# Reordering of the prologue (x loads, layer-norm statistics, first weight maxima), the projection/transposition interleave, the attention sigmoids and the group-0 feed-forward copies

A Trainium2 kernel in raw Bass, reviewed for correctness before it was run.

## The reference

~~~python
import math
import jax, jax.numpy as jnp
from jax import lax
import numpy as np
D_MODEL = 1024
BATCH = 1
SEQ = 2048
DEPTH = 1
DEC_BATCH = 1
DEC_SEQ = 32
PAST_LEN = 512
CHUNK = 64
MIX_WIDTH = D_MODEL
POOL_WIDTH = MIX_WIDTH // 2
POOL_WINDOWS = (2, 4, 8, 16)
POOL_GROUPS = len(POOL_WINDOWS)
POOL_GROUP_WIDTH = POOL_WIDTH // POOL_GROUPS
POOL_HIST = max(POOL_WINDOWS) - 1
SB_WIDTH = MIX_WIDTH - POOL_WIDTH
SB_HEAD_DIM = 64
SB_HEADS = SB_WIDTH // SB_HEAD_DIM
SB_SCALE = 1.0 / math.sqrt(SB_HEAD_DIM)
QBLOCK = 128
D_FF = int(math.ceil(8 * D_MODEL / 3 / 256)) * 256
DEEPNORM_ALPHA = (2 * DEPTH) ** 0.25
DEEPNORM_BETA = (8 * DEPTH) ** -0.25
LN_EPS = 1e-5
kernel_name = "pool_stickbreak_hybrid_stream_step"
def layer_norm(x, gain=None, bias=None):
    xf = x.astype(jnp.float32)
    mu = jnp.mean(xf, axis=-1, keepdims=True)
    xc = xf - mu
    var = jnp.mean(xc * xc, axis=-1, keepdims=True)
    y = xc * lax.rsqrt(var + LN_EPS)
    if gain is not None:
        y = y * gain.astype(jnp.float32) + bias.astype(jnp.float32)
    return y
def multiscale_pool(u_ext, n_hist, w_pool_l, scale_l):
    b, l, c = u_ext.shape
    t = l - n_hist
    uf = u_ext.astype(jnp.float32)
    cs = jnp.concatenate([jnp.zeros((b, 1, c), jnp.float32), jnp.cumsum(uf, axis=1)], axis=1)
    end = n_hist + 1 + jnp.arange(t)
    cs_end = cs[:, n_hist + 1:]
    cur = uf[:, n_hist:]
    groups = []
    for g, w in enumerate(POOL_WINDOWS):
        sl = slice(g * POOL_GROUP_WIDTH, (g + 1) * POOL_GROUP_WIDTH)
        start = jnp.maximum(end - w, 0)
        count = (end - start).astype(jnp.float32)[None, :, None]
        win_sum = cs_end[..., sl] - jnp.take(cs[..., sl], start, axis=1)
        groups.append(win_sum / count - cur[..., sl])
    pooled = jnp.stack(groups, axis=2)
    mixed = jnp.einsum("btgc,gcd->btgd", pooled, w_pool_l.astype(jnp.float32)).reshape(b, t, c)
    return mixed * scale_l.astype(jnp.float32)
def stick_breaking_block(q_blk, q_pos, k, v, k_pos):
    z = jnp.einsum("bqhd,bkhd->bhqk", q_blk.astype(jnp.float32), k.astype(jnp.float32)) * SB_SCALE
    mask = k_pos[None, :] < q_pos[:, None]
    log_1mb = jnp.where(mask, jax.nn.log_sigmoid(-z), 0.0)
    log_a = jax.nn.log_sigmoid(z) + lax.cumsum(log_1mb, axis=3, reverse=True) - log_1mb
    a = jnp.where(mask, jnp.exp(log_a), 0.0)
    return jnp.einsum("bhqk,bkhd->bqhd", a, v.astype(jnp.float32))
def stick_breaking_prompt(q, k, v):
    b, s, h, d = q.shape
    nb = s // QBLOCK
    qb = q.reshape(b, nb, QBLOCK, h, d).transpose(1, 0, 2, 3, 4)
    k_pos = jnp.arange(s)
    def one_block(args):
        blk, i = args
        q_pos = i * QBLOCK + jnp.arange(QBLOCK)
        return stick_breaking_block(blk, q_pos, k, v, k_pos)
    out = lax.map(one_block, (qb, jnp.arange(nb)))
    return out.transpose(1, 0, 2, 3, 4).reshape(b, s, h, d)
def stick_breaking_sample(q, k_all, v_all, n_past):
    t = q.shape[1]
    k_pos = jnp.arange(k_all.shape[1])
    q_pos = n_past + jnp.arange(t)
    return stick_breaking_block(q, q_pos, k_all, v_all, k_pos)
def token_mixers(h, w_in_l, w_pool_l, pool_scale_l, hist):
    b, t, _ = h.shape
    proj = h @ w_in_l
    u = proj[..., :POOL_WIDTH]
    o = POOL_WIDTH
    q = proj[..., o:o + SB_WIDTH].reshape(b, t, SB_HEADS, SB_HEAD_DIM)
    k = proj[..., o + SB_WIDTH:o + 2 * SB_WIDTH].reshape(b, t, SB_HEADS, SB_HEAD_DIM)
    v = proj[..., o + 2 * SB_WIDTH:o + 3 * SB_WIDTH].reshape(b, t, SB_HEADS, SB_HEAD_DIM)
    if hist is None:
        u_ext, n_hist = u, 0
        sb = stick_breaking_prompt(q, k, v)
    else:
        cache_k_l, cache_v_l, pool_l = hist
        u_ext, n_hist = jnp.concatenate([pool_l, u], axis=1), POOL_HIST
        sb = stick_breaking_sample(q, jnp.concatenate([cache_k_l, k], axis=1),
                                   jnp.concatenate([cache_v_l, v], axis=1), cache_k_l.shape[1])
    pool_out = multiscale_pool(u_ext, n_hist, w_pool_l, pool_scale_l)
    mixed = jnp.concatenate([pool_out, sb.reshape(b, t, SB_WIDTH)], axis=-1).astype(h.dtype)
    return mixed, k, v, u_ext[:, -POOL_HIST:]
def run_trunk(x, c, hist, w_ada, b_ada, w_in, w_pool, pool_scale, w_o,
              ln1_g, ln1_b, w_gu, w_down, ln2_g, ln2_b):
    dt = x.dtype
    ks, vs, ps = [], [], []
    cond = jax.nn.silu(c)
    for l in range(DEPTH):
        mod = (cond @ w_ada[l] + b_ada[l]).astype(jnp.float32)[:, None, :]
        sh1, sc1, g1, sh2, sc2, g2 = jnp.split(mod, 6, axis=-1)
        h = (layer_norm(x) * (1.0 + sc1) + sh1).astype(dt)
        layer_hist = None if hist is None else (hist[0][l], hist[1][l], hist[2][l])
        mixed, k, v, pool_state = token_mixers(h, w_in[l], w_pool[l], pool_scale[l], layer_hist)
        mix_out = (mixed @ w_o[l]).astype(jnp.float32)
        x = layer_norm(DEEPNORM_ALPHA * x.astype(jnp.float32) + g1 * mix_out, ln1_g[l], ln1_b[l]).astype(dt)
        h = (layer_norm(x) * (1.0 + sc2) + sh2).astype(dt)
        gu = h @ w_gu[l]
        ff = ((jax.nn.silu(gu[..., :D_FF]) * gu[..., D_FF:]) @ w_down[l]).astype(jnp.float32)
        x = layer_norm(DEEPNORM_ALPHA * x.astype(jnp.float32) + g2 * ff, ln2_g[l], ln2_b[l]).astype(dt)
        ks.append(k)
        vs.append(v)
        ps.append(pool_state)
    return x, jnp.stack(ks), jnp.stack(vs), jnp.stack(ps)
def setup_inputs(seed: int = 0) -> dict:
    key = jax.random.key(seed)
    kk = jax.random.split(key, 20)
    f32 = jnp.float32
    nrm = lambda k, shape: jax.random.normal(k, shape, f32)
    v_col = jnp.concatenate([jnp.ones((POOL_WIDTH + 2 * SB_WIDTH,), f32),
                             jnp.full((SB_WIDTH,), DEEPNORM_BETA, f32)])
    return {
        "x_prompt": nrm(kk[0], (BATCH, SEQ, D_MODEL)),
        "x_sample": nrm(kk[1], (DEC_BATCH, DEC_SEQ, D_MODEL)),
        "cache_k": nrm(kk[2], (DEPTH, DEC_BATCH, PAST_LEN, SB_HEADS, SB_HEAD_DIM)),
        "cache_v": DEEPNORM_BETA * nrm(kk[3], (DEPTH, DEC_BATCH, PAST_LEN, SB_HEADS, SB_HEAD_DIM)),
        "state_pool": nrm(kk[4], (DEPTH, DEC_BATCH, POOL_HIST, POOL_WIDTH)),
        "c_prompt": nrm(kk[5], (BATCH, D_MODEL)),
        "c_sample": nrm(kk[6], (DEC_BATCH, D_MODEL)),
        "w_ada": 0.5 * D_MODEL ** -0.5 * nrm(kk[7], (DEPTH, D_MODEL, 6 * D_MODEL)),
        "b_ada": 0.02 * nrm(kk[8], (DEPTH, 6 * D_MODEL)),
        "w_in": D_MODEL ** -0.5 * nrm(kk[9], (DEPTH, D_MODEL, POOL_WIDTH + 3 * SB_WIDTH)) * v_col,
        "w_pool": POOL_GROUP_WIDTH ** -0.5 * nrm(kk[10], (DEPTH, POOL_GROUPS, POOL_GROUP_WIDTH, POOL_GROUP_WIDTH)),
        "pool_scale": 1.0 + 0.1 * nrm(kk[11], (DEPTH, POOL_WIDTH)),
        "w_o": DEEPNORM_BETA * MIX_WIDTH ** -0.5 * nrm(kk[12], (DEPTH, MIX_WIDTH, D_MODEL)),
        "ln1_g": 1.0 + 0.02 * nrm(kk[13], (DEPTH, D_MODEL)),
        "ln1_b": 0.02 * nrm(kk[14], (DEPTH, D_MODEL)),
        "w_gu": D_MODEL ** -0.5 * nrm(kk[15], (DEPTH, D_MODEL, 2 * D_FF)),
        "w_down": DEEPNORM_BETA * D_FF ** -0.5 * nrm(kk[16], (DEPTH, D_FF, D_MODEL)),
        "ln2_g": 1.0 + 0.02 * nrm(kk[17], (DEPTH, D_MODEL)),
        "ln2_b": 0.02 * nrm(kk[18], (DEPTH, D_MODEL)),
    }
def reference(x_prompt, x_sample, cache_k, cache_v, state_pool, c_prompt, c_sample,
              w_ada, b_ada, w_in, w_pool, pool_scale, w_o, ln1_g, ln1_b,
              w_gu, w_down, ln2_g, ln2_b):
    y_prompt, new_k_prompt, new_v_prompt, new_pool_prompt = run_trunk(
        x_prompt, c_prompt, None, w_ada, b_ada, w_in, w_pool, pool_scale, w_o,
        ln1_g, ln1_b, w_gu, w_down, ln2_g, ln2_b)
    y_sample, new_k_sample, new_v_sample, new_pool_sample = run_trunk(
        x_sample, c_sample, (cache_k, cache_v, state_pool), w_ada, b_ada, w_in, w_pool, pool_scale, w_o,
        ln1_g, ln1_b, w_gu, w_down, ln2_g, ln2_b)
    return (y_prompt, y_sample, new_k_prompt, new_v_prompt, new_pool_prompt,
            new_k_sample, new_v_sample, new_pool_sample)
_drawn_inputs = setup_inputs
def setup_inputs(seed=0):
    import zlib
    import numpy as np
    out = dict(_drawn_inputs(seed))
    spreads = {}
    factors = {'cache_k': 8.0,
     'cache_v': 7.297,
     'state_pool': 4.718,
     'pool_scale': 5.304,
     'ln1_g': 20.531,
     'ln1_b': 21.55,
     'ln2_g': 23.292,
     'ln2_b': 23.719,
     'w_gu': 3.612,
     'w_down': 3.615}
    for name, (base, spread) in spreads.items():
        noise = np.random.default_rng([zlib.crc32(name.encode()), seed]).standard_normal(out[name].shape)
        drawn = base * np.exp(spread * noise) if base else spread * noise
        out[name] = __import__('jax').numpy.asarray(drawn.astype(out[name].dtype))
    for name, factor in factors.items():
        out[name] = (out[name] * factor).astype(out[name].dtype)
    return out
~~~

## The kernel before

This version passed the check below.

Parts that the change does not touch are left out, as marked.

~~~python
import concourse.bass as bass
from concourse import mybir
from contextlib import ExitStack
f32 = mybir.dt.float32
f16 = mybir.dt.float16
bf16 = mybir.dt.bfloat16
i32 = mybir.dt.int32
ALU = mybir.AluOpType
ACT = mybir.ActivationFunctionType
AX = mybir.AxisListType
RMAX = bass.bass_isa.ReduceOp.max
P = 128
D = 1024
KD = D // P
SEQ = 2048
NT = SEQ // P
TS = 32
TOK = SEQ + TS
PAST = 512
HIST = 15
PW = 512
SBW = 512
HD = 64
NH = SBW // HD
NPAIR = NH // 2
FF = 2816
NF = FF // P
BLK = 512
ALPHA = 2.0 ** 0.25
EPS = 1e-5
SCALE = HD ** -0.5
TOP = 12
FAR = -1.0e30
HW = P * KD * 2
LN_ROOT = 32.0
def encoder_step(nc, x_prompt, x_sample, cache_k, cache_v, state_pool, c_prompt, c_sample,
# ... lines 37 to 41 left out
    with ctx:
        def sb(name, shape, dt):
            return ctx.enter_context(nc.sbuf_tensor(name, shape, dt))
        def sem(name):
            return ctx.enter_context(nc.semaphore(name))
        q_s_dram = nc.dram_tensor("q_s_dram", (NPAIR, P, TS), f32).ap()
        k_s_dram = nc.dram_tensor("k_s_dram", (NPAIR, P, TS), f32).ap()
        q_hl_dram = nc.dram_tensor("q_hl_dram", (NPAIR, 2, P, SEQ), f16).ap()
        k_hl_dram = nc.dram_tensor("k_hl_dram", (NPAIR, 2, P, SEQ), f16).ap()
        pool_dram = nc.dram_tensor("pool_dram", (4, P, TOK), f32).ap()
        x1_dram = nc.dram_tensor("x1_dram", (TOK, D), f32).ap()
        gs_dram = nc.dram_tensor("gs_dram", (NF, P, 7, 2, 512), f16).ap()
        dn_dram = nc.dram_tensor("dn_dram", (NF, P, 2, D), f16).ap()
# ... lines 55 to 66 left out
        WORK = 33400
        work = sb("work", [P, WORK], f32)
        ps = ctx.enter_context(nc.psum_tensor("ps", [P, 8, 512], f32))
# ... lines 70 to 76 left out
        C_SGU, C_SWD, C_SWO, C_SMIX = 5, 6, 7, 8
        C_FGU, C_FWD, C_FWO, C_FMIX, C_SHID, C_FHID = 9, 10, 11, 12, 13, 14
        C_F1, C_F2, C_FWOMIX, C_FDOWN = 15, 16, 17, 18
        C_W, C_W2 = 20, 30
        C_EPS = 19
        C_PSCALE = 24
        C_BOUND = 28
        C_POOLMAX = 36
        C_VMAX = 40
        C_TS, C_TF = 64, 72
        C_ZNOW = 61
        C_SPARE = 63
        C_Z = 80
        C_INV = 46
        def c1(i, n=1):
            return col[:, i:i + n]
        A_X = [w32(1024 * i, 1024) for i in range(6)] + [w32(22528, 1024), w32(23552, 1024)]
        A_WADA = w32(6144, 16384).rearrange("p (s k n) -> p s k n", s=8, k=KD)
        A_FULL = w32(24576, 4096).rearrange("p (q k n) -> p q k n", q=4, k=2)
        A_HISTROW = w32(28672, 512)
        A_CROW = w32(29184, 128)
        A_BROW = w32(29312, 128)
        A_CSIG = w32(29440, 16)
        A_STAT = [w32(29456 + 16 * i, 16) for i in range(8)]
        A_MROW = w32(29840, 2048)
        A_SFULL = w32(29584, 256).rearrange("p (k t) -> p k t", k=KD)
        CT = cond_t
        SEL = fold[:, 0:2]
        B_RAW = [w32(6144, 1024), w32(7168, 1024)]
        B_HL = [w16(8192, 2048), w16(9216, 2048), w16(16576, 2048)]
        UW = 2112
        B_U = [w32(10240, UW), w32(19200, UW), w32(10240, UW), w32(0, UW)]
        B_S = [w32(12352, UW), w32(14464, UW)]
        B_THL = [w16(23360 + 2048 * s, 4096).rearrange("p (h t) -> p h t", h=2) for s in range(2)]
        B_VT = [w32(12352, TOK), w32(14464, TOK)]
        B_STG = [w32(at, 512) for at in (16576, 17088, 17600, 19200)]
        B_WPOOL = w32(17600, 512)
        B_NPOOL = w32(18112, 1024)
        B_QT = [w32(19200, TOK), w32(21280, TOK)]
        B_MAX = [w32(27456, 2048), w32(29504, 2048)]
        HIST_T = w32(31552, 60)
        C_Q = [w16(3072 * e, 2048) for e in range(2)]
        C_K = [w16(3072 * e + 1024, 4096).rearrange("p (h t) -> p h t", h=2) for e in range(2)]
        PRP = 2052
        C_PR = w32(6144, 4 * PRP)
        C_A = [w32(at, 2048).rearrange("p (j n) -> p j n", j=4) for at in (24624, 26672, 14352)]
        C_POOL = w32(16400, TOK)
        C_ADA = w32(18480, 2048).rearrange("p (k n) -> p k n", k=KD)
        C_V = [w32(22576 + D * e, D).rearrange("p (i c) -> p i c", c=HD) for e in range(2)]
        C_AT = [w32(28720 + 512 * i, 512) for i in range(4)]
        C_ST = [w32(at, 512) for at in (20528, 21040, 30768, 31280)]
        C_OLOW = w32(31792, 512)
        C_QS = w32(23600, 128).rearrange("p (h t) -> p h t", h=4)
        C_KS = w32(23728, 128).rearrange("p (h t) -> p h t", h=4)
        C_VN = w32(23856, 512)
        C_SST = w32(24368, 128)
        C_CK = w32(24624, 2048).rearrange("p (i c) -> p i c", c=512)
        C_SAT = [w32(24624, 640), w32(25264, 640)]
        C_CV = w32(26672, 2048).rearrange("p (i c) -> p i c", c=512)
        C_CKT = w32(28720, 2048).rearrange("p (h t) -> p h t", h=4)
        C_SP = [w32(30768, 548), w32(31316, 548)]
        C_SA = [w32(31864, 544), w32(32408, 544)]
        C_TRI = work[:, 32560:32816].bitcast(bf16)
        MOD_ROW = w32(32304, 256)
        D_SLOT = (0, 1024, 2048, 16400, 17424, 18448, 22576, 19472, 20496, 21520)
        D_RAW = [w32(D_SLOT[k], 1024) for k in range(KD)]
        D_WO = [w16(D_SLOT[(k + 8) % 10], 2048).rearrange("p (h n) -> p h n", h=2) for k in range(KD)]
        D_G1 = w32(3072, 2048).rearrange("p (b n) -> p b n", b=2)
        D_LN1 = [w32(5120, 1024), w32(19472, 1024)]
        D_X = [w32(6144, 1024), w32(7168, 1024)]
        D_R = [w32(8192, 1024), w32(9216, 1024)]
        D_X1 = [w32(10240, 1024), w32(11264, 1024)]
        D_XH = [w32(12288, 1024), w32(13312, 1024)]
        D_HF = [w32(14352, 1024), w32(15376, 1024)]
        D_STAT = [w32(22544, 16), w32(22560, 16)]
        E_HID = w16(0, NF * 2 * 768).rearrange("p (j h t) -> p j h t", j=NF, h=2)
        E_X1 = [w32(16896 + 1024 * i, 1024) for i in range(3)]
        E_G2 = w32(19968, 2048).rearrange("p (b n) -> p b n", b=2)
        E_H = w32(22016, 384)
        E_STAT = [w32(22400 + 16 * i, 16) for i in range(3)]
        E_GRAW = [w32(22576, 2048), w32(14848, 2048), w32(28720, 2048)]
        E_GHL = [w16(24624 + 2048 * s, 4096).rearrange("p (h w k n) -> p h w k n", h=2, w=2, k=KD) for s in range(2)]
        E_TSUM = [w32(30768, 512), w32(31280, 512)]
        E_THL = [w16(at, 4096).rearrange("p (q h n) -> p q h n", q=4, h=2) for at in (28720, 19968, 11776)]
        E_S = {1: w16(16896, 3072).rearrange("p (k h t) -> p k h t", k=4, h=2),
               2: w16(18432, 3072).rearrange("p (k h t) -> p k h t", k=4, h=2),
               3: ln2_rows.rearrange("p b n -> p (b n)")[:, 0:1536].bitcast(f16).rearrange("p (k h t) -> p k h t", k=4, h=2)}
        E_PLUS, E_MINUS = w16(33328, P), w16(22448, P)
        E_C2 = [w32(32176, 384), ln2_rows[:, 1, 512:896]]
        E_GS = [w16(24624 + 3584 * s, 7168).rearrange("p (q h k n) -> p q h k n", q=7, h=2, k=4) for s in range(2)]
        E_C1, E_C3 = [w32(22016, 384), w32(31792, 384)], w32(32560, 384)
        E_SIG2 = w32(32944, 384)
        E_SUM = [w32(22576 + 384 * i, 384) for i in range(3)]
        E_DHL = [w16(at, 2048).rearrange("p (h n) -> p h n", h=2)
                 for at in (24624, 25648, 26672, 27696, 22576, 23600, 28720, 29744, 30768)]
        E_DRAW = [w32(28720 + 1024 * i, 1024) for i in range(3)] + [w32(22576, 1024), w32(23600, 1024)]
        E_TMP = w32(31792, 1024)
        E_SIG, E_T = w32(31792, 384), w32(32176, 384)
# ... lines 175 to 206 left out
        ada_in, mod_new = sem("ada_in"), sem("mod_new")
        z_mm, sg_set, be_set, scan_set, prod_set = (sem("z_mm"), sem("sg_set"), sem("be_set"),
                                                    sem("scan_set"), sem("prod_set"))
        at_mm, at_act, at_dve, av_mm = sem("at_mm"), sem("at_act"), sem("at_dve"), sem("av_mm")
# ... lines 211 to 248 left out
        PB = TOK // 5
        RAMP = [(0, 512), (512, 512), (1024, 512), (1536, 272), (1808, 272)]
# ... lines 251 to 262 left out
        TERMS = [(0, 0), (0, 1), (1, 0)]
        PRJ = C_PR.rearrange("p (j n) -> p j n", j=4)
        UNITS = [(b, kc) for b in range(4) for kc in range(b, -1, -1)]
        NU = len(UNITS)
        NTILE = 4 * NU * NH
# ... lines 268 to 280 left out
        ADA_AT = [NU * h + u for h in range(6) for u in (0, 3, 6)][1:17]
        FIN_TURN, FIN_SPREAD = 4 * (6 * NU + 1) + 1, 4 * (6 * NU + 3) + 1
        TOP_COL, TOP_DIAG = small[:, 16:17], small[:, 17:22]
        E_BLKS = [((0, 384), (384, 384)), ((768, 384), (1152, 384)), ((1536, 272), (1808, 272))]
        HID_AT = (0, 2 * NF, 4 * NF, 6 * NF)
# ... lines 286 to 292 left out
        PASSES = [((0, 3), (1, 0), (2, 1)), ((3, 2), (4, 3), (5, 1)), ((6, 3), (7, 0), (8, 1)),
                  ((9, 2), (10, 3), (11, 1)), ((12, 3), (13, 0), (14, 1)), ((15, 2), (16, 3))]
        GS_AT = {1: 0, 2: 1, 6: 2, 5: 3, 7: 4, 4: 5, 3: 6}
        T_AT = (1, 0, 2, 3)
        CUT = 3
# ... lines 298 to 307 left out
        ALL_STORED = 64 * NF
# ... lines 309 to 321 left out
        GS_STEPS = [steps_from(first_slab(grp)) for grp in range(3)]
        GS_MM = [{key: at + 1 for at, key in enumerate(steps)} for steps in GS_STEPS]
        MM_AT = [2 * CUT + 7 * max(0, NF * grp - CUT) for grp in range(4)]
# ... lines 325 to 341 left out
        LAST_SLABS = 6
# ... lines 343 to 346 left out
        DN_AT = {key: at + 1 for at, key in enumerate((p, j, i) for p in range(6) for j, i in down_steps(p))}
# ... lines 348 to 351 left out
        DN_PLACE = [0, 1, 2, 3, 6, 7, 8]
# ... lines 353 to 359 left out
        DN_LANDED = [*wd_raw, *landed]
# ... lines 361 to 365 left out
        ALL_SPLIT = ALL_STORED + 16 * NF
# ... lines 367 to 382 left out
        MAXIMA = [("g", i) for i in range(22)] + [("d", i) for i in range(11)] + [("o", i) for i in range(4)] + [("v", 0)]
        MAX_OF = [0] * 4 + [2] * 2 + [4] * 6 + [3] * 3 + [1]
        MAX_AT = [sum(MAX_OF[:c]) for c in range(17)]
        w_ada_k = w_ada[0].rearrange("(k p) n -> p k n", p=P)
        block = ctx.enter_context(nc.Block())
        @block.sync
        def _(sp):
            sp.dma_start(A_CROW[0:KD, :], c_prompt.rearrange("b (k p) -> (b k) p", p=P)).then_inc(cond_in, 16)
            sp.dma_start(A_CROW[KD:2 * KD, :], c_sample.rearrange("b (k p) -> (b k) p", p=P)).then_inc(cond_in, 16)
            sp.dma_start(A_BROW[0:48, :], b_ada[0:1, :].rearrange("o (r p) -> (o r) p", p=P)).then_inc(cond_in, 16)
            def load_ada(s):
                sp.dma_start(A_WADA[:, s, :, :], w_ada_k[:, :, 256 * s:256 * (s + 1)]).then_inc(wada_in[s // 2], 16)
            def load_x(t):
                if t >= 8:
                    sp.wait_ge(a_tr, 8 * (t // 4 - 1))
                if t < NT:
                    at = 1024 * (t % 8) if t % 8 < 6 else 22528
                    sp.dma_start(w32(at, 2048).rearrange("p (i d) -> p i d", i=2),
                                 xp_t[t:t + 2].rearrange("i p d -> p i d")).then_inc(landed[t % 8 // 2], 16)
                else:
                    sp.dma_start(A_X[0][0:TS, :], x_sample[0]).then_inc(landed[0], 16)
            def load_w(c, s):
                sp.dma_start(B_RAW[s].rearrange("p (k n) -> p k n", k=KD), w_in_c[c]).then_inc(w_in_raw[s], 16)
            for t in (0, 2):
                load_x(t)
            for s in range(8):
                load_ada(s)
            sp.wait_ge(ada_mm, 1)
            load_w(0, 0)
            for t in (4, 6):
                load_x(t)
            load_w(1, 1)
            sp.dma_start(A_HISTROW[0:HIST, :], state_pool[0, 0]).then_inc(misc_in, 16)
            sp.dma_start(col[:, C_PSCALE:C_PSCALE + 4],
                         pool_scale[0].rearrange("(g p) -> p g", p=P),
                         allow_slow_non_contiguous=True).then_inc(misc_in, 16)
            sp.wait_ge(ada_mm, 8)
            sp.dma_start(B_WPOOL.rearrange("p (g n) -> p g n", g=4),
                         w_pool[0].rearrange("g p n -> p g n")).then_inc(misc_in, 16)
            for t in range(8, NT, 2):
                load_x(t)
            def next_w(c):
                sp.wait_ge(w_lo, c + 1)
                load_w(c + 2, c % 2)
            next_w(0)
            next_w(1)
            load_x(NT)
            sp.wait_ge(a_lo, 17)
            sp.wait_ge(npool_mm, 1)
            def load_max(n):
# ... lines 433 to 547 left out
            for h in range(NH):
# ... lines 549 to 565 left out
                if h == 7:
                    sp.wait_ge(z_mm, 4 * NU * 7)
                    for k in range(KD):
                        if k == 6:
                            sp.wait_ge(av_mm, 4 * NU * 7)
                        sp.dma_start(D_RAW[k], w_o_k[k]).then_inc(wo_raw, 16)
            sp.wait_ge(scan_set, NTILE)
            sp.wait_ge(prod_set, NTILE)
            sp.wait_ge(at_mm, NTILE)
            sp.dma_start(D_X[0], xp_t[0]).then_inc(dx_in[0], 16)
            sp.dma_start(C_CK, cache_k[0, 0].rearrange("(i p) h d -> p i (h d)", p=P)).then_inc(smp_in, 16)
            sp.dma_start(D_LN1[0], ln1_g[0:1, :].partition_broadcast(P)).then_inc(ln_in, 16)
            sp.wait_ge(wo_lo, KD)
            sp.dma_start(D_LN1[1], ln1_b[0:1, :].partition_broadcast(P)).then_inc(ln_in, 16)
            sp.wait_ge(av_mm, NTILE)
            sp.dma_start(D_X[1], xp_t[1]).then_inc(dx_in[1], 16)
            sp.dma_start(C_QS, q_s_dram.rearrange("h p t -> p h t")).then_inc(smp_in, 16)
# ... lines 583 to 712 left out
        def _(pool):
# ... lines 714 to 726 left out
            own.done(pool.memset(c1(C_NEGHALF), -0.5))
            own.done(pool.memset(c1(C_EPS), EPS))
            own.wait()
            pool.memset(ones_r[:, :], 1.0).then_inc(consts_set, 1)
            def rstd(stat):
                own.done(pool.tensor_tensor(stat[:, 14:15], stat[:, 13:14], c1(C_EPS), ALU.add))
                own.wait()
                return pool.tensor_tensor(stat[:, 15:16], stat[:, 14:15], c1(C_NEGHALF), ALU.pow)
            def all_max(dst, src):
                return pool.partition_all_reduce(dst, src, P, RMAX)
            def rstd_a(t):
                pool.wait_ge(a_aggr, t + 1)
                rstd(A_STAT[t % 8]).then_inc(a_rstd, 1)
            def weight_max(c):
                s = c % 2
                pool.wait_ge(w_mx, c + 1)
                all_max(small[:, 8 + s:9 + s], small[:, 6 + s:7 + s]).then_inc(w_ar, 1)
            for t in range(NT + 1):
                rstd_a(t)
                if t == 5:
                    weight_max(1)
            weight_max(2)
            own.done(pool.memset(C_TRI, 0.0))
            own.wait()
            own.done(pool.memset(C_TRI[:, 3 * P:4 * P], 1.0))
            own.wait()
            pool.affine_select(out=C_TRI[:, 3 * P:4 * P], in_=C_TRI[:, 3 * P:4 * P], compare_op=ALU.is_ge, fill=0.0,
                               base=0, pattern=[[1, P]], channel_multiplier=-1).then_inc(consts_set, 1)
            for c in range(3, 16):
                weight_max(c)
            pool.memset(c1(C_SPARE), 0.0)
            def product(m):
                u, h, b, kc, j, w = tile_of(m)
                a = C_A[u % 3][:, j, :]
                n = w
                pool.wait_ge(be_set, m // 2 + 1)
                if kc == b:
                    n = w - 1
                    own.done(pool.affine_select(out=a[:, w - P:w], in_=a[:, w - P:w], compare_op=ALU.is_ge, fill=0.0,
# ... lines 766 to 778 left out
            blk = 0
            for m in range(NTILE + 12):
                if m < NTILE:
                    product(m)
                if m >= 11 and ends_block(m - 11):
                    if blk // 4 % 2:
                        pair_split(blk, min(m + 1, NTILE))
                    blk += 1
            def rstd_d(ready, done, n, s):
# ... lines 788 to 900 left out
        def _(act):
# ... lines 902 to 1049 left out
            def plus(m):
                u, h, b, kc, j, w = tile_of(m)
                n, z = pair_width(m), m % 4
                act.wait_ge(z_mm, m + 2)
                if u >= 3:
                    act.wait_ge(at_mm, 4 * u - 8)
                elif u == 2 and j == 0:
                    act.wait_ge(kvt_mm, 40)
                    act.wait_ge(vmax_set, 4)
                act.activation(C_A[u % 3][:, j:j + 2, 0:n], ps[:, z:z + 2, 0:n], ACT.Sigmoid,
                               scale=c1(C_Z + 2 * (h // 2) + 1)).then_inc(be_set, 1)
                if j == 0 and u in ADA_AT:
                    i = ADA_AT.index(u)
                    if i:
                        act.wait_ge(at_mm, 4 * ADA_AT[i - 1] + 2)
                    act.activation(MOD_ROW, ps[:, 0, 256:512], ACT.Identity).then_inc(mod_new, 1)
            def minus(m):
                u, h, b, kc, j, w = tile_of(m)
                n, z = pair_width(m), m % 4
                act.activation(ps[:, z:z + 2, 0:n], ps[:, z:z + 2, 0:n], ACT.Sigmoid,
                               scale=c1(C_Z + 2 * (h // 2))).then_inc(sg_set, 1)
            def at_copy(k):
                u, h, b, kc, kt, w = tile_of(k)
                j0 = kt * P if kc == b else 0
                if k == 0:
                    act.wait_ge(mix_set, 1)
                act.wait_ge(at_mm, k + 1)
                if k >= 4:
                    act.wait_ge(av_mm, k - 3)
                act.activation(C_AT[k % 4][:, j0:BLK], ps[:, 4 + k % 2, j0:BLK], ACT.Identity,
                               scale=c1(C_SMIX)).then_inc(at_act, 1)
            def head_low(blk, k):
                act.wait_ge(av_mm, k + 1)
                if blk:
                    act.wait_ge(o_scaled, blk)
                act.activation(C_OLOW[0:HD, :], ps[HD:P, 6 + blk % 2, :], ACT.Identity).then_inc(o_low, 1)
            def pool_high(g, q):
                act.wait_ge(pool_in, 16 * (g + 1))
                if q < 4:
                    at = slice(BLK * q, BLK * (q + 1))
                else:
                    at = slice(SEQ, TOK)
                act.activation(hidden_t[:, g, 0, at], C_POOL[:, at], ACT.Identity, scale=c1(C_SMIX)).then_inc(pool_hi, 1)
            def wo_high(k):
                act.wait_ge(wo_raw, 16 * KD)
                act.wait_ge(fin_set, 1)
                if k < 2:
                    act.wait_ge(o_split, 14)
                else:
                    act.wait_ge(wo_lo, k - 1)
                act.activation(D_WO[k][:, 0, :], D_RAW[k], ACT.Identity, scale=c1(C_SWO)).then_inc(wo_hi, 1)
            act.wait_ge(wm_done, len(MAXIMA))
            plus(0)
            minus(0)
            rows_out(38)
            rows_out(39)
            blk = 0
            for m in range(NTILE + 9):
                if m % 2 == 0 and m + 2 < NTILE:
                    plus(m + 2)
                    minus(m + 2)
                if 5 <= m < NTILE + 5 and m % 4 != 2:
                    at_copy(m - 5)
                if m >= 8 and ends_block(m - 8):
                    head_low(blk, m - 8)
                    blk += 1
                h, at = m // (4 * NU), m % (4 * NU)
                if NTILE - 3 <= m < NTILE + 5:
                    wo_high(m - NTILE + 3)
                if h < NH and h % 2 == 0 and 21 <= at < 31 and at % 2 == 1:
                    pool_high(h // 2, (at - 21) // 2)
            def sample_sigmoids(g):
                act.wait_ge(smp_mm, g + 5)
                for dst, sc in ((C_SP[g], -SCALE), (C_SA[g], SCALE)):
                    act.activation(dst[:, 0:PAST], ps[:, 6, 0:PAST], ACT.Sigmoid, scale=sc).then_inc(ssig, 1)
                    act.activation(dst[:, PAST:PAST + TS], ps[:, 7, 0:TS], ACT.Sigmoid, scale=sc).then_inc(ssig, 1)
            def tile_d(t, s, first=False, rows=P, group=0):
                act.wait_ge(d_tr, t + 1)
                if not first:
                    act.wait_ge(d_lo, t - 1)
# ... lines 1130 to 1181 left out
            def copy2(grp, j):
# ... lines 1183 to 1188 left out
                act.activation(second(grp, j)[:, 0:n], ps[:, bank_of(grp, j), 0:n], ACT.Identity).then_inc(c_set, 1)
            def copy3(grp, j):
                n = half_width(grp)
                act.wait_ge(gu_mm, product_n(grp, 7, j))
# ... lines 1193 to 1275 left out
                    sum_split(1, 1)
                else:
                    if j == 1:
                        token_high(1)
                    sum_split(j + 1, 1)
                    if j == 2:
                        token_high(3)
            copy1(0, CUT)
            for j in range(CUT, NF):
                if j + 1 < NF:
                    gu_split(j + 1, (j + 1) % 2, product_n(0, 3, j - 1) if j > CUT else 2 * CUT)
                else:
                    act.wait_ge(gu_lo, sum_n(NF - 1, 3))
                    load_dn(0)
                    load_dn(1)
                if j > CUT:
                    high_half(0, j - 1, 0)
                sigmoid1(0, j)
                copy2(0, j)
                copy3(0, j)
                if j + 1 < NF:
                    sum_split(j + 1, 0)
                else:
                    act.wait_ge(gu_mm, product_n(0, 3, NF - 2))
                    act.wait_ge(gs_stored, stored_n(NF - 2))
                    dn_split(0)
                if j + 1 < NF:
                    sum_split(j + 1, 1)
                    copy1(0, j + 1)
                else:
                    dn_split(1)
                    act.wait_ge(gs_stored, ALL_STORED)
                    load_dn(2)
                    load_dn(3)
                sigmoid2(0, j)
                high_half(0, j, 1)
            high_half(0, NF - 1, 0)
            act.wait_ge(gu_mm, MM_AT[1])
            for g in range(2, NF):
                if g >= 4:
                    act.wait_ge(dn_mm, slab_used(g - 4))
                    act.wait_ge(gs_stored, ALL_STORED + 16 * (g - 3))
                dn_split(g)
                if g in (6, 10):
                    gate_rows(g // 4 - 1)
            for g in range(NF, 2 * NF):
                load_split(g)
            for grp in (1, 2):
                g0 = 2 * NF * grp
                copy1(grp, 0)
                for j in range(NF):
# ... lines 1327 to 1329 left out
                    copy2(grp, j)
                    copy3(grp, j)
                    if j + 1 < NF:
                        copy1(grp, j + 1)
# ... lines 1334 to 1339 left out
        def _(v):
# ... lines 1341 to 1353 left out
            def stats(x, stat, rows, aggr):
# ... lines 1355 to 1357 left out
                v.bn_aggr(stat[0:rows, 12:14], stat[0:rows, 0:12]).then_inc(aggr, 1)
            def stats_a(t, rows=P):
                v.wait_ge(landed[t % 8 // 2], 16 * (t // 8 + 1))
                stats(A_X[t % 8], A_STAT[t % 8], rows, a_aggr)
            def xhat_a(t, rows=P):
                x, stat = A_X[t % 8][0:rows, :], A_STAT[t % 8][0:rows, :]
                v.wait_ge(a_rstd, t + 1)
                v.tensor_scalar(x, x, stat[:, 12:13], stat[:, 15:16], ALU.subtract, ALU.mult).then_inc(a_xhat, 1)
            def low_a(g, q):
                v.wait_ge(a_hi, 4 * g + q + 1)
                hi, lo = [hidden_t[:, 2 * q:2 * q + 2, half, BLK * g:BLK * (g + 1)] for half in range(2)]
# ... lines 1369 to 1381 left out
            v.memset(small[:, 64:65], 0.0).then_inc(ct_set, 1)
            def mod_scale(vec, top, s_col, f_col, bound):
                flat = [mod_t[:, vec + i, :, :].rearrange("p k b -> p (k b)") for i in range(2)]
                step(v.tensor_tensor(small[:, 4:5], top[:, 0:1], top[:, 1:2], ALU.add))
                step(v.tensor_scalar(c1(bound), small[:, 4:5], LN_ROOT, None, ALU.mult))
                pow2(c1(bound), c1(s_col), c1(f_col))
                own.done(v.tensor_scalar(flat[0], flat[0], c1(s_col), None, ALU.mult))
                return v.tensor_scalar(flat[1], flat[1], c1(s_col), None, ALU.mult)
            def mod_maxima(vec, dst):
                flat = [mod_t[:, vec + i, :, :].rearrange("p k b -> p (k b)") for i in range(2)]
                step(v.tensor_scalar(flat[1], flat[1], 1.0, None, ALU.add))
                own.done(abs_max(dst[:, 0:1], flat[0]))
                return abs_max(dst[:, 1:2], flat[1])
            def ada_rows(s):
                v.wait_ge(ada_mm, s + 1)
                v.tensor_copy(A_MROW[:, 256 * s:256 * (s + 1)], ps[:, 2 + s % 2, 256:512]).then_inc(ada_row, 1)
            def top_of(turned, n):
                step(v.tensor_reduce(TOP_COL[0:n, :], turned, AX.X, ALU.max))
                return v.tensor_scalar(TOP_DIAG[0:n, 0:n], ident[0:n, 0:n], TOP_COL[0:n, :], None, ALU.mult)
            ada_rows(0)
            stats_a(0)
            stats_a(1)
            ada_rows(1)
            xhat_a(0)
            stats_a(2)
            ada_rows(2)
            xhat_a(1)
            stats_a(3)
            ada_rows(3)
            xhat_a(2)
            xhat_a(3)
            for s in range(4, 8):
                ada_rows(s)
            v.wait_ge(mod_turned, 1)
            both = mod_t[:, 0:2, :, :].rearrange("p v k b -> p (v k b)")
            step(v.tensor_tensor(both, both, ps[:, 0, 0:32], ALU.add))
            mod_maxima(0, small[:, 0:2]).then_inc(mod_max, 1)
            v.wait_ge(mod_ar, 1)
            top_of(ps[0:2, 2, 64:192], 2).then_inc(mod_max, 1)
            v.wait_ge(mod_ar, 2)
            step(v.tensor_copy(small[:, 2:4], ps[:, 3, 0:2]))
            mod_scale(0, small[:, 2:4], C_SH, C_FH, C_BOUND).then_inc(mod_set, 1)
            def prep_max(c):
                s = c % 2
                v.wait_ge(w_in_raw[s], 16 * (c // 2 + 1))
                if c >= 3:
                    v.wait_ge(proj_out, 5 * (c - 1))
                abs_max(small[:, 6 + s:7 + s], B_RAW[s]).then_inc(w_mx, 1)
            def prep_split(c):
                prep_scale(c)
                prep_low(c)
            def prep_scale(c):
                s = c % 2
                v.wait_ge(w_ar, c + 1)
# ... lines 1436 to 1445 left out
                v.tensor_tensor(c1(w_col(c) + 1), c1(w_col(c) + 1), c1(C_FH), ALU.mult).then_inc(w_s, 1)
            def prep_low(c):
                s = c % 2
                v.wait_ge(w_hi, c + 1)
# ... lines 1450 to 1469 left out
                                ALU.subtract).then_inc(pooled_set, 1)
            def last_rows(g):
                v.wait_ge(npool_mm, g + 2)
                v.tensor_copy(B_NPOOL[0:HIST, :].rearrange("p (b n) -> p b n", b=2)[:, :, g * P:(g + 1) * P],
                              ps[0:HIST, 7, 0:2 * P].rearrange("p (b n) -> p b n", b=2)).then_inc(npool_out, 1)
            def pool_max(g):
                v.wait_ge(wpool_out, 5 * (g + 1))
                abs_max(c1(C_POOLMAX + g), B_S[g % 2][:, 0:TOK]).then_inc(rmax_set, 1)
            def low_part(c, src):
                v.wait_ge(t_hi, c - 3)
                v.scalar_tensor_tensor(B_THL[c % 2][:, 1, :], src[:, 0:SEQ], c1(C_TS + c - 4), B_THL[c % 2][:, 0, :],
                                       ALU.mult, ALU.subtract).then_inc(t_lo, 1)
            def weight_maxima(first, last):
                for n in range(first, last):
                    kind, at = MAXIMA[n]
                    dst = c1(C_VMAX + 4) if kind == "v" else wmax[:, n:n + 1]
                    v.wait_ge(wm_in[n % 2], 16 * (n // 2 + 1))
                    abs_max(dst, B_MAX[n % 2]).then_inc(wm_done, 1)
            prep_max(0)
            stats_a(4)
            v.wait_ge(mod_ar, 3)
            top_of(ps[0:1, 2, 64:192], 1).then_inc(mod_max, 1)
            v.wait_ge(mod_ar, 4)
            v.tensor_copy(small[:, 8:9], ps[:, 3, 4:5]).then_inc(w_ar, 1)
            prep_scale(0)
            low_a(0, 0)
            xhat_a(4)
            low_a(0, 1)
            stats_a(5)
            low_a(0, 2)
            prep_low(0)
            low_a(0, 3)
            xhat_a(5)
            prep_max(1)
            stats_a(6)
            prep_scale(1)
            xhat_a(6)
            stats_a(7)
            prep_low(1)
            xhat_a(7)
            for g in (1, 2):
                t = 4 * g + 4
                stats_a(t)
                stats_a(t + 1)
                xhat_a(t)
                low_a(g, 0)
                stats_a(t + 2)
                xhat_a(t + 1)
                low_a(g, 1)
                stats_a(t + 3)
                xhat_a(t + 2)
                low_a(g, 2)
                xhat_a(t + 3)
                low_a(g, 3)
            low_a(3, 0)
            stats_a(NT, TS)
            low_a(3, 1)
            xhat_a(NT, TS)
            prep_max(2)
            low_a(3, 2)
            prep_scale(2)
            low_a(3, 3)
            v.wait_ge(a_hi, 17)
            v.tensor_tensor(hidden_t[:, :, 1, SEQ:TOK], A_SFULL, hidden_t[:, :, 0, SEQ:TOK],
# ... lines 1534 to 1540 left out
            v.wait_ge(npool_out, 1)
            prep_low(2)
            pool_rows(0)
            last_rows(0)
            prep_max(3)
            prep_scale(3)
            prep_low(3)
            last_rows(1)
            for c in range(3, 16):
                if c < 15:
                    prep_max(c + 1)
                    prep_scale(c + 1)
                if c < 8:
                    prep_low(c + 1)
                if c < 6:
                    pool_max(c - 3)
# ... lines 1557 to 1563 left out
                if 8 <= c < 15:
                    prep_low(c + 1)
                if c >= 8:
                    weight_maxima(middle, MAX_AT[c + 1])
# ... lines 1568 to 1666 left out
            blk = 0
            for m in range(NTILE + 10):
                if m < NTILE:
                    scan(m)
                if m == 0:
                    mix_top()
                if m == 1:
                    mix_scale()
                if 6 <= m < NTILE + 6 and m % 4 == 3:
                    at_copy(m - 6)
                if m >= 9 and ends_block(m - 9):
# ... lines 1678 to 1680 left out
                if h < NH and h % 2 == 0 and 23 <= at < 33 and at % 2 == 1:
                    pool_low(h // 2, (at - 23) // 2)
                if NTILE - 2 <= m < NTILE + 6:
                    wo_low(m - NTILE + 2)
                if m == 224:
                    fin_maxima()
# ... lines 1687 to 1846 left out
            SLOT_OF = dict(pair for tiles in PASSES for pair in tiles)
# ... lines 1848 to 1952 left out
        def _(pe):
# ... lines 1954 to 1956 left out
            pe.transpose(ps[:, 7, 64:112], A_BROW[0:48, :], ident[0:48, 0:48]).then_inc(ct_mm, 1)
            def turn_a(g, k):
                n = 8 * g + k
                pe.wait_ge(a_xhat, 4 * g + 4)
# ... lines 1961 to 1972 left out
            for s in range(8):
                if s == 6:
                    for k in range(4):
                        turn_a(0, k)
                pe.wait_ge(wada_in[s // 2], 32)
                if s >= 2:
# ... lines 1979 to 1994 left out
            pe.transpose(ps[0:1, 2, 64:192], small[:, 6:7], ident[:, :]).then_inc(mod_ar, 1)
            turn_a(0, 4)
            turn_a(0, 5)
            pe.wait_ge(mod_max, 3)
            pe.matmul(ps[:, 3, 4:5], ones_r[0:1, :], TOP_DIAG[0:1, 0:1], start=True, stop=True).then_inc(mod_ar, 1)
            turn_a(0, 6)
            turn_a(0, 7)
            def weights_in(c):
                pe.wait_ge(w_hi, c + 1)
                pe.wait_ge(w_lo, c + 1)
            def project_block(c, blk):
                at, n, bank = proj_block(c, blk)
                for k in range(KD):
                    for wh, xh in TERMS:
                        mm = pe.matmul(ps[:, bank, 0:n], w_home(c)[:, wh * KD * P + k * P:wh * KD * P + (k + 1) * P],
                                       hidden_t[:, k, xh, at:at + n],
                                       start=(k == 0 and (wh, xh) == (0, 0)),
                                       stop=(k == KD - 1 and (wh, xh) == TERMS[-1]))
                mm.then_inc(proj_mm, 1)
            def project_two(blk):
                for c in range(2):
                    if blk == 0:
                        weights_in(c)
                    if blk >= 2:
                        pe.wait_ge(proj_out, proj_n(c, blk - 2))
                    if c == 0:
                        pe.wait_ge(a_lo, 4 * blk + 4 if blk < 4 else 17)
                    project_block(c, blk)
                    if blk < 3:
                        for k in range(4 * c, 4 * c + 4):
                            turn_a(blk + 1, k)
            def project(c):
                weights_in(c)
                for blk in range(5):
                    if c == 2:
                        pe.wait_ge(proj_out, (9, 10, 7, 8, 10)[blk])
                    else:
                        pe.wait_ge(proj_out, 5 * c + blk - 4)
                    project_block(c, blk)
                    if c == 2 and blk < 2:
                        last_rows(blk)
                    if c in (3, 4) and blk == 1:
                        last_rows(c - 1)
                    if c == 2 and 1 <= blk < 4:
                        mix_pool(0, 2 * blk - 2, min(2 * blk, 5))
                    if c == 6 and 1 <= blk < 4:
                        mix_pool(3, 2 * blk - 2, min(2 * blk, 5))
                    if c == 3 and blk >= 2:
                        mix_pool(1, 2 * blk - 4, min(2 * blk - 2, 5))
                    if c == 4 and blk >= 3:
# ... lines 2045 to 2157 left out
            def first_mix(k):
                pe.wait_ge(wo_hi, k + 1)
                pe.wait_ge(wo_lo, k + 1)
                if k == 0:
                    pe.wait_ge(o_split, 13)
                    pe.wait_ge(scan_set, NTILE - 2)
                for n in range(2):
                    for xh, wh in TERMS:
# ... lines 2166 to 2179 left out
            pe.matmul(ps[:, 7, 256:257], ones_r[0:1, :], TOP_DIAG[0:1, 0:1], start=True, stop=True).then_inc(mix_ar, 1)
            for m in range(NTILE + 7):
                if m + 3 < NTILE:
                    scores(m + 3)
                if m == 5:
                    pe.wait_ge(kvt_out, 40)
                    pe.wait_ge(mix_set, 1)
                if 5 <= m < NTILE + 5:
                    turn_weights(m - 5)
                if m >= 8 and m % 2 == 0:
                    weigh(m - 8)
                    weigh(m - 7)
                if m >= NTILE + 1:
                    first_mix(m - NTILE - 1)
            first_mix(6)
            first_mix(7)
# ... lines 2196 to 2273 left out
            gate_turn(0, 4)
            pe.wait_ge(scan_set, NTILE)
            mix_out(1, 1)
            pe.wait_ge(o_scaled, 32)
# ... lines 2278 to 2447 left out
INPUTS = ["x_prompt", "x_sample", "cache_k", "cache_v", "state_pool", "c_prompt", "c_sample",
          "w_ada", "b_ada", "w_in", "w_pool", "pool_scale", "w_o", "ln1_g", "ln1_b",
          "w_gu", "w_down", "ln2_g", "ln2_b"]
OUTPUTS = [(1, SEQ, D), (1, TS, D), (1, 1, SEQ, NH, HD), (1, 1, SEQ, NH, HD), (1, 1, HIST, PW),
           (1, 1, TS, NH, HD), (1, 1, TS, NH, HD), (1, 1, HIST, PW)]
def kernel(**inputs):
# ... lines 2454 to 2458 left out
    for name in INPUTS:
        a = np.ascontiguousarray(inputs[name])
        arrays[f"in_{name}"] = a
        args.append(nc.dram_tensor(f"in_{name}", a.shape, mybir.dt.from_np(a.dtype), kind="ExternalInput").ap())
    for i, shape in enumerate(OUTPUTS):
        args.append(nc.dram_tensor(f"out_{i}", shape, f32, kind="ExternalOutput").ap())
# ... lines 2465 to 2468 left out
~~~

## The change

The change aims to shorten stalls by reordering work across engines. All eight first x tiles are loaded and normalised before the adaLN rows are drained, and the maxima and scales of the first two `w_in` chunks are computed together. The tensor engine transposes the next token group before each projection block instead of after it. On the scalar engine the second sigmoid of each score pair moves one iteration later, and `copy3` moves behind the first `sum_split`.

~~~diff
--- before.py
+++ after.py
@@ -402,16 +402,14 @@
                 else:
                     sp.dma_start(A_X[0][0:TS, :], x_sample[0]).then_inc(landed[0], 16)
             def load_w(c, s):
                 sp.dma_start(B_RAW[s].rearrange("p (k n) -> p k n", k=KD), w_in_c[c]).then_inc(w_in_raw[s], 16)
-            for t in (0, 2):
+            for t in range(0, 8, 2):
                 load_x(t)
             for s in range(8):
                 load_ada(s)
             sp.wait_ge(ada_mm, 1)
             load_w(0, 0)
-            for t in (4, 6):
-                load_x(t)
             load_w(1, 1)
             sp.dma_start(A_HISTROW[0:HIST, :], state_pool[0, 0]).then_inc(misc_in, 16)
             sp.dma_start(col[:, C_PSCALE:C_PSCALE + 4],
                          pool_scale[0].rearrange("(g p) -> p g", p=P),
@@ -742,9 +740,9 @@
                 pool.wait_ge(w_mx, c + 1)
                 all_max(small[:, 8 + s:9 + s], small[:, 6 + s:7 + s]).then_inc(w_ar, 1)
             for t in range(NT + 1):
                 rstd_a(t)
-                if t == 5:
+                if t == 7:
                     weight_max(1)
             weight_max(2)
             own.done(pool.memset(C_TRI, 0.0))
             own.wait()
@@ -1065,8 +1063,9 @@
                     act.activation(MOD_ROW, ps[:, 0, 256:512], ACT.Identity).then_inc(mod_new, 1)
             def minus(m):
                 u, h, b, kc, j, w = tile_of(m)
                 n, z = pair_width(m), m % 4
+                act.wait_ge(be_set, m // 2 + 1)
                 act.activation(ps[:, z:z + 2, 0:n], ps[:, z:z + 2, 0:n], ACT.Sigmoid,
                                scale=c1(C_Z + 2 * (h // 2))).then_inc(sg_set, 1)
             def at_copy(k):
                 u, h, b, kc, kt, w = tile_of(k)
@@ -1106,9 +1105,10 @@
             blk = 0
             for m in range(NTILE + 9):
                 if m % 2 == 0 and m + 2 < NTILE:
                     plus(m + 2)
-                    minus(m + 2)
+                if m % 2 == 1 and m + 1 < NTILE:
+                    minus(m + 1)
                 if 5 <= m < NTILE + 5 and m % 4 != 2:
                     at_copy(m - 5)
                 if m >= 8 and ends_block(m - 8):
                     head_low(blk, m - 8)
@@ -1291,15 +1291,15 @@
                 if j > CUT:
                     high_half(0, j - 1, 0)
                 sigmoid1(0, j)
                 copy2(0, j)
-                copy3(0, j)
                 if j + 1 < NF:
                     sum_split(j + 1, 0)
                 else:
                     act.wait_ge(gu_mm, product_n(0, 3, NF - 2))
                     act.wait_ge(gs_stored, stored_n(NF - 2))
                     dn_split(0)
+                copy3(0, j)
                 if j + 1 < NF:
                     sum_split(j + 1, 1)
                     copy1(0, j + 1)
                 else:
@@ -1397,21 +1397,14 @@
                 v.tensor_copy(A_MROW[:, 256 * s:256 * (s + 1)], ps[:, 2 + s % 2, 256:512]).then_inc(ada_row, 1)
             def top_of(turned, n):
                 step(v.tensor_reduce(TOP_COL[0:n, :], turned, AX.X, ALU.max))
                 return v.tensor_scalar(TOP_DIAG[0:n, 0:n], ident[0:n, 0:n], TOP_COL[0:n, :], None, ALU.mult)
-            ada_rows(0)
             stats_a(0)
-            stats_a(1)
-            ada_rows(1)
-            xhat_a(0)
-            stats_a(2)
-            ada_rows(2)
-            xhat_a(1)
-            stats_a(3)
-            ada_rows(3)
-            xhat_a(2)
-            xhat_a(3)
-            for s in range(4, 8):
+            for t in range(1, 8):
+                stats_a(t)
+                xhat_a(t - 1)
+            xhat_a(7)
+            for s in range(8):
                 ada_rows(s)
             v.wait_ge(mod_turned, 1)
             both = mod_t[:, 0:2, :, :].rearrange("p v k b -> p (v k b)")
             step(v.tensor_tensor(both, both, ps[:, 0, 0:32], ALU.add))
@@ -1485,32 +1478,24 @@
                     dst = c1(C_VMAX + 4) if kind == "v" else wmax[:, n:n + 1]
                     v.wait_ge(wm_in[n % 2], 16 * (n // 2 + 1))
                     abs_max(dst, B_MAX[n % 2]).then_inc(wm_done, 1)
             prep_max(0)
-            stats_a(4)
+            prep_max(1)
             v.wait_ge(mod_ar, 3)
             top_of(ps[0:1, 2, 64:192], 1).then_inc(mod_max, 1)
             v.wait_ge(mod_ar, 4)
             v.tensor_copy(small[:, 8:9], ps[:, 3, 4:5]).then_inc(w_ar, 1)
             prep_scale(0)
-            low_a(0, 0)
-            xhat_a(4)
-            low_a(0, 1)
-            stats_a(5)
-            low_a(0, 2)
+            prep_scale(1)
+            for q in range(3):
+                low_a(0, q)
             prep_low(0)
             low_a(0, 3)
-            xhat_a(5)
-            prep_max(1)
-            stats_a(6)
-            prep_scale(1)
-            xhat_a(6)
-            stats_a(7)
-            prep_low(1)
-            xhat_a(7)
             for g in (1, 2):
                 t = 4 * g + 4
                 stats_a(t)
+                if g == 1:
+                    prep_low(1)
                 stats_a(t + 1)
                 xhat_a(t)
                 low_a(g, 0)
                 stats_a(t + 2)
@@ -2012,18 +1997,18 @@
                                        stop=(k == KD - 1 and (wh, xh) == TERMS[-1]))
                 mm.then_inc(proj_mm, 1)
             def project_two(blk):
                 for c in range(2):
+                    if blk < 3:
+                        for k in range(4 * c, 4 * c + 4):
+                            turn_a(blk + 1, k)
                     if blk == 0:
                         weights_in(c)
                     if blk >= 2:
                         pe.wait_ge(proj_out, proj_n(c, blk - 2))
                     if c == 0:
                         pe.wait_ge(a_lo, 4 * blk + 4 if blk < 4 else 17)
                     project_block(c, blk)
-                    if blk < 3:
-                        for k in range(4 * c, 4 * c + 4):
-                            turn_a(blk + 1, k)
             def project(c):
                 weights_in(c)
                 for blk in range(5):
                     if c == 2:
~~~

## The check

The check is the build for the chip, then a run in the instruction-level simulator with its race detector on. The run must end, and the outputs must be finite and agree with the reference within bounds. The ways it can end:

A. it passes
B. a data race: two accesses to the same memory (SBUF, PSUM or DRAM) that nothing orders, a PSUM bank conflict among them
C. a semaphore race: a wait that different increments can meet, or an increment or clear that is not ordered with a wait and can change what the wait sees
D. deadlock or hang: instructions wait on each other for ever, whether the build finds the cycle, the simulator stops, or the run times out
E. NaN or inf turns up in an output or on the way
F. wrong values: finite, but they differ from the reference by more than the check allows
G. a read of memory that was never written or still holds another tile's data, or an access out of bounds
H. the build refuses the kernel: no space, an operand or instruction that the hardware rules do not allow, or a check of the builder such as low-precision accumulation
I. the chip stops the program with an error

## The review, before the run

**Loads.** `load_x(4)` and `load_x(6)` now go out before the `w_ada` slices. They write columns 4096–6143 and 22528–24575, while `A_WADA` covers 6144–22527, so nothing overlaps. `B_RAW[0]` and `B_RAW[1]` (6144–8191) lie exactly inside `w_ada` slice 0, and `sp.wait_ge(ada_mm, 1)` still precedes both weight loads. Each `landed[i]` still gets one 16 per round. Safe.

**Statistics.** `a_aggr`, `a_rstd` and `a_xhat` keep their order 0..7. Pool's `rstd_a(0..7)` needs only `a_aggr`. `stats_a(8)` reuses `A_STAT[0]` after `xhat_a(0)` in Vector order. The tensor engine's `ada` loop now waits for the later `ada_rows`, but no x load among the first eight depends on `ada_mm`. There is no cycle.

**`weight_max(1)` at `t == 7`.** Pool needs `w_mx >= 2`. `prep_max(1)` precedes `stats_a(8)` on Vector, so Pool does not block `rstd_a(8)` for ever. Leaving it at `t == 5` would have stalled Pool, because `xhat_a(5)` and later need `a_rstd`.

**`w_ar`.** Two engines increment this semaphore:
- Vector, for chunk 0: `v.tensor_copy(small[:, 8:9], ps[:, 3, 4:5]).then_inc(w_ar, 1)`.
- Pool, for chunk 1: `all_max(small[:, 8 + s:9 + s], ...).then_inc(w_ar, 1)`.

`prep_scale(c)` waits with `v.wait_ge(w_ar, c + 1)`, so chunk 0 takes the value 1 to mean that `small[:, 8:9]` is written.

Before the change, `prep_max(1)` stood after that copy and after `prep_scale(0)` on Vector. Pool's `w_mx >= 2` therefore ordered its increment behind both.

Now `prep_max(1)` stands directly after `prep_max(0)`. It is ahead of the `mod_ar` 3 wait, `top_of`, the `mod_ar` 4 wait and the copy. Pool has passed `rstd_a(7)`, since `xhat_a(7)` needed it, and `w_mx` is 2 at once. Pool's all-reduce runs beside the Vector/PE round trip, and `weight_max` has no wait on `w_ar` or `mod_ar`.

The first increment can therefore come from either engine. If Pool is first, `w_ar` reaches 1 with `small[:, 9:10]` written, and `prep_scale(0)` may read `small[:, 8:9]` while the copy is in flight. The Trainium skill's VectorE page says that program order alone does not make such a same-engine read-after-write safe. Even if the copy happens to win, Pool's increment is unordered with the wait for 1. The wait for 2 in `prep_scale(1)` needs both increments and is sound. This place deserves the least trust.

**Projection.** `turn_a(1, 0..3)` needs `a_xhat` 8, which is already reached. `turn_a(2, …)` needs `a_xhat` 12; Vector reaches it through `low_a(1, 0..2)`, whose transposes have been issued by then. `load_x(12)` needs `a_tr` 16, reached before `project_block(1, 0)`. `prep_low(1)` sits behind `stats_a(8)`, which needs only `a_tr` 8. The scalar engine's own order here is not shown, so a small deadlock risk remains.

**Sigmoids.** `plus(m)` runs for every even m, and in the loop `minus` for each follows one iteration later, the last being `minus(NTILE-2)` at m = NTILE−3. `be_set` reaches m/2+1 from `plus(m)`, so the new wait is met. It also orders the in-place PSUM write after the read.

`scan(m)` still waits for `sg_set`. The items now ahead of `minus(m+2)`, such as `at_copy(m-5)`, need scores up to m+3 and hence only `scan(m-1)`. There is no cycle. The `MOD_ROW` read still precedes `minus` in ACT order.

**Feed-forward.** The copies keep their relative order on `c_set`. Product 7 precedes product 3 in `GS_STEPS`, and `sum_split` keeps its own order. A cycle through hidden Vector or Pool code is possible but unsupported. It would also come much later in the run.

**Numerics, shapes and dtypes** are unchanged.

Chances: A 14, B 9, C 64, D 8, E 1, F 2, G 1, H 1, I 0.

Forecast: C

## The result

The version failed with a semaphore race.

~~~text
SemaphoreRace: DVE (I-7959) increments semaphore 134:w_ar from 1 to 2 and is not ordered after PE (I-12751)'s wait for it >= 1, which can be met by Pool (I-1197) (incremented it to 1) and also by this update: on hardware the wait may pass after either.
~~~

## The repair

A later version passed the same check. Against the failing version:

~~~diff
--- before.py
+++ after.py
@@ -1473,23 +1473,23 @@
                 v.scalar_tensor_tensor(B_THL[c % 2][:, 1, :], src[:, 0:SEQ], c1(C_TS + c - 4), B_THL[c % 2][:, 0, :],
                                        ALU.mult, ALU.subtract).then_inc(t_lo, 1)
             def weight_maxima(first, last):
                 for n in range(first, last):
                     kind, at = MAXIMA[n]
                     dst = c1(C_VMAX + 4) if kind == "v" else wmax[:, n:n + 1]
                     v.wait_ge(wm_in[n % 2], 16 * (n // 2 + 1))
                     abs_max(dst, B_MAX[n % 2]).then_inc(wm_done, 1)
             prep_max(0)
-            prep_max(1)
             v.wait_ge(mod_ar, 3)
             top_of(ps[0:1, 2, 64:192], 1).then_inc(mod_max, 1)
             v.wait_ge(mod_ar, 4)
             v.tensor_copy(small[:, 8:9], ps[:, 3, 4:5]).then_inc(w_ar, 1)
+            prep_max(1)
             prep_scale(0)
             prep_scale(1)
             for q in range(3):
                 low_a(0, q)
             prep_low(0)
             low_a(0, 3)
             for g in (1, 2):
                 t = 4 * g + 4
                 stats_a(t)
~~~

## Which parts matter

Each of these was run through the same check:

- only the part of the repair at lines 1482 to 1482 (from `prep_max(1)`) of the failing version: deadlocked ("DeadlockException: Deadlock detected! / simulate(): machine quiescent with 30 timeline(s) still parked — deadlock: /   core 0 I-1197: parked on SemWait { wait: SyncWait { sync_type: semaphore, id: 133, ant_name: Some("w_mx"), wait_mode: sem_ge_imm, wait_value: Some(2), wait_reg: None }, receive_overhead_ns: 35 }")
- only the part of the repair at lines 1487 to 1487 (from `prep_scale(0)`) of the failing version: failed with a semaphore race, as before

## Why

The fault is the place of `prep_max(1)` on the Vector engine, directly after `prep_max(0)`. It lets Pool make the first increment of `w_ar`.

Two engines increment `w_ar` at the start. For chunk 0 it is Vector's `v.tensor_copy(small[:, 8:9], ps[:, 3, 4:5]).then_inc(w_ar, 1)`. For chunk 1 it is `all_max(...).then_inc(w_ar, 1)` in Pool's `weight_max(1)`, which waits only with `pool.wait_ge(w_mx, c + 1)`, that is for 2. A wait for 1 is sound only if Vector's copy always comes first.

In the version before, `prep_max(1)` stood behind that copy in Vector's order. `w_mx` could not be 2 until the copy had been issued and finished, so Pool's increment followed it.

In the failing version `prep_max(0)` and `prep_max(1)` are both issued before Vector reaches `v.wait_ge(mod_ar, 3)`, so `w_mx` can be 2 while Vector waits there. The first eight `stats_a` calls lie earlier in Vector's order, so Pool can finish `rstd_a(7)` and enter `weight_max(1)`. It can then run beside the chain of the `mod_ar` 3 wait, `top_of`, the PE matmul, the `mod_ar` 4 wait and the copy. Nothing orders the two.

The message shows Pool winning. Pool (I-1197) took `w_ar` to 1 and DVE (I-7959) took it from 1 to 2. I-1197 is `weight_max(1)`: the deadlock run shows the same instruction parked on `w_mx` at 2. I-7959 fits the copy, the only Vector increment of `w_ar` printed. The wait that was caught belongs to PE (I-12751).

No PE wait on `w_ar` is printed, so it stands in the lines left out. It must come after the matmul into `ps[:, 3, 4:5]` in PE order. In the passing version the first `w_ar` increment needed `mod_ar` at 4, which that matmul supplies, so an earlier PE wait would have hung.

The repair moves `prep_max(1)` to just behind the copy. Vector now raises `w_ar` to 1, then `w_mx` to 2, and only then can Pool raise `w_ar` to 2. Every wait for 1 is met first by the copy. This restores the ordering the semaphore relied on, so it is a cure rather than a way of quieting the checker.

Both halves of the move are needed:
- With the insertion alone the early `prep_max(1)` remains and the race remains.
- With the deletion alone no call for chunk 1 is left. In Vector's order `prep_scale(1)`, which waits for `w_ar` at 2, precedes `prep_max(2)`, the next increment of `w_mx`. Pool stands in `weight_max(1)`, waiting for `w_mx` at 2, before the `w_ar` increment that Vector needs. That run deadlocked.

The repair leaves every other part of the change as it was: the x loads, `t == 7` for `weight_max(1)`, the moved `minus`, `copy3`, and the projection interleave. The later version passed with them, so none of them is the fault. `prep_scale(1)` waits for 2, so it was sound in either order.

The evidence does not settle what the PE wait protects, nor whether Vector's own wait in `prep_scale(0)` would also have been reported.

## On a chip

It can do harm on a chip: the tool says that "on hardware the wait may pass after either", and nothing in the printed code orders Pool's increment after Vector's copy, so PE may go on before `ps[:, 3, 4:5]` has been copied out. `prep_scale(0)` may read `small[:, 8:9]` while the copy is in flight, and what else gets damaged depends on what PE does after that wait, which is not shown. If it writes that bank, the Trainium skill's PSUM page says that a PE write together with a Vector read of one bank and quadrant raises a collision error and can give the reader wrong data.

## The review in hindsight

The review was right. The deciding step was to list who increments `w_ar` and to ask what had kept the two in order: "Pool's `w_mx >= 2` therefore ordered its increment behind both." Moving `prep_max(1)` removed that, and "The first increment can therefore come from either engine" is what the tool reported, with Pool first.

The review gave the endangered wait as Vector's in `prep_scale(0)`. The tool named one on PE, which lies in lines left out and could not have been seen.

One side remark is off by one. The review wrote that leaving `weight_max(1)` at `t == 5` "would have stalled Pool, because `xhat_a(5)` and later need `a_rstd`". `rstd_a(5)` runs before that call, so `xhat_a(5)` would have been served and `xhat_a(6)` would be the first to block. `xhat_a(6)` now precedes `prep_max(1)` in Vector's order, so by the code that would be a deadlock (not run).

## What to carry to other kernels

When two engines increment one semaphore and waits count on who comes first, find the line that orders the increments. It may be an unrelated-looking call whose place in one engine's stream holds back the other engine. When such a call is moved earlier, recheck every wait for a lower count, on all engines. When it is moved back, check that it is called exactly once: here a missing call deadlocked, and an extra early one left the race.
